# A change to a kernel

A Trainium2 kernel in raw Bass. Each change is traced through the code before it is run; then its result is given, and at the end why.

## The inputs

From the reference program:

~~~python
D_MODEL = 1024
BATCH = 1
SEQ = 512
DEPTH = 1
DEC_BATCH = 8
DEC_SEQ = 1
PAST_LEN = 4096
PAGE_SIZE = 128
MLA_HEADS = 8
MLA_NOPE = 64
MLA_ROPE = 32
MLA_V = 64
KV_RANK = 128
ROPE_THETA = 10000.0
FOX_HEADS = 8
FOX_DIM = 64
D_MIX = MLA_HEADS * MLA_V + FOX_HEADS * FOX_DIM
Q_BLOCK = 128
SPLITS = (MLA_HEADS * MLA_NOPE, MLA_HEADS * MLA_ROPE, KV_RANK, MLA_ROPE,
          FOX_HEADS * FOX_DIM, FOX_HEADS * FOX_DIM, FOX_HEADS * FOX_DIM, FOX_HEADS)
D_IN_PROJ = MLA_HEADS * (MLA_NOPE + MLA_ROPE) + KV_RANK + MLA_ROPE + 3 * FOX_HEADS * FOX_DIM + FOX_HEADS
PEER_HEADS = 8
PEER_KEYS = 128
PEER_EXPERTS = PEER_KEYS * PEER_KEYS
PEER_DKEY = 256
PEER_TOPK = 16
PEER_BLOCK = 128
NORM_EPS = 1e-6
NEG_INF = -1e30
kernel_name = 'hybrid_mla_fox_peer_step'
~~~

The reference program's inputs, by name, type and shape:

~~~text
x_prompt: float32 [1, 512, 1024]
x_sample: float32 [8, 1, 1024]
cache_mla_latent: float32 [1, 320, 128, 128]
cache_mla_kpe: float32 [1, 320, 128, 32]
cache_fox_k: float32 [1, 320, 128, 8, 64]
cache_fox_v: float32 [1, 320, 128, 8, 64]
cache_fox_logf: float32 [1, 320, 128, 8]
page_table: int32 [8, 32]
g_attn: float32 [1, 1024]
w_in: float32 [1, 1024, 2472]
b_forget: float32 [1, 8]
g_q_nope: float32 [1, 64]
g_q_pe: float32 [1, 32]
g_ckv: float32 [1, 128]
g_k_pe: float32 [1, 32]
w_ukv: float32 [1, 128, 1024]
g_k_nope: float32 [1, 64]
g_fox_q: float32 [1, 64]
g_fox_k: float32 [1, 64]
g_out_mla: float32 [1, 512]
g_out_fox: float32 [1, 512]
w_o: float32 [1, 1024, 1024]
g_ffn: float32 [1, 1024]
w_peer_q: float32 [1, 1024, 2048]
peer_sub_keys: float32 [1, 8, 2, 128, 128]
peer_u: float32 [1, 16384, 1024]
peer_v: float32 [1, 16384, 1024]
~~~

## The kernel

This version passes the check below. Parts that the changes do not touch are left out, as marked.

~~~python
from contextlib import ExitStack
import numpy as np
import concourse.bass as bass
from concourse import mybir
ALU = mybir.AluOpType
ACT = mybir.ActivationFunctionType
AX = mybir.AxisListType
F32 = mybir.dt.float32
U32 = mybir.dt.uint32
I32 = mybir.dt.int32
P = 128
D = 1024
DC = D // P
T = 512
NB = T // P
BD = 8
PAST = 4096
PAGE = 128
NPG = PAST // PAGE
H = 8
NOPE = 64
RP = 32
VD = 64
R = 128
# ... lines 25 to 28 left out
WIN = 2472
PHEADS = 8
NHP = 2 * PHEADS
# ... lines 32 to 34 left out
S_MLA = float(KM) ** -0.5
# ... lines 36 to 41 stand in the diff
GS = 456
C_ID, C_MASK, C_TRI, C_ONES, C_COS, C_SIN, C_DIM, C_IOTA, C_END = 0, 128, 256, 384, 512, 592, 672, 706, 722
E_HM, E_BT, E_B, E_VE, E_PAR, E_MOD, E_END = 0, 256, 384, 392, 1416, 1418, 1420
def build(nc, x_prompt, x_sample, w_in, w_k, w_v, w_kT, w_o, w_q, sub_keys, gains, g_cols, g_ffn, consts, dec_consts,
          pages, page_rows, kt_pool, kpe_pool, vn_pool, logf_pool, peer_u, peer_v,
          y_prompt, y_sample, lat_p, kpe_p, fk_p, fv_p, lf_p, lat_s, kpe_s, fk_s, fv_s, lf_s):
    ctx = ExitStack()
    with ctx:
        def sb(name, shape, dt=F32):
            return ctx.enter_context(nc.sbuf_tensor(name, shape, dt))
        def sem(name):
            return ctx.enter_context(nc.semaphore(name))
# ... lines 54 to 63 left out
        win = part(0, DC * WIN).rearrange("p (c n) -> p c n", c=DC)
# ... lines 65 to 75 left out
        xnT = part(172, D).rearrange("p (c t) -> p c t", c=DC)
        wk = part(176, 512)
        wv = part(178, 512)
# ... lines 79 to 81 left out
        wq = part(0, DC * 2048).rearrange("p (c n) -> p c n", c=DC)
        wo = part(64, DC * D).rearrange("p (c n) -> p c n", c=DC)
        qpT = part(128, NHP * P).rearrange("p (g t) -> p g t", g=NHP)
        skT = part(136, NHP * P).rearrange("p (g k) -> p g k", g=NHP)
        sc = part(160, 3 * NHP * P).rearrange("p (i g k) -> p i g k", i=3, g=NHP)
# ... lines 87 to 96 left out
        dcon = part(77, E_END)
# ... lines 98 to 106 left out
        wo_s = part(16, DC * D).rearrange("p (c n) -> p c n", c=DC)
        WQ_S = [160, 168, 176, 0, 8, 48, 56, 144]
# ... lines 109 to 114 stand in the diff
        xTs = part(91, 64).rearrange("p (c t) -> p c t", c=DC)
        qTs = part(91.25, 128).rearrange("p (g t) -> p g t", g=NHP)
        wvs = part(68, 512)
        xs2 = part(64, D)[0:BD, :]
# ... lines 119 to 123 left out
        lgf = dsm[:, 320:352]
# ... lines 125 to 130 stand in the diff
        gf = sb("gf", [P, D])
        con = sb("con", [P, C_END])
        gs = sb("gs", [P, GS])
        gT = sb("gT", [P, 2 * DC])
        ssa = sb("ssa", [P, 4])
        ssv = sb("ssv", [P, 34])
# ... lines 137 to 147 left out
        idxT = sb("idxT", [P, P], U32)
# ... lines 149 to 152 left out
        topi = sb("topi", [P, NHP, TOPK], U32)
        topf = sb("topf", [P, NHP, TOPK])
        mrep = sb("mrep", [P, 256])
        oneh = mrep
        cand = topi[:, :, :].rearrange("p a b -> p (a b)").bitcast(F32)
        bpos = sb("bpos", [P, 3, TOPK], U32)
# ... lines 159 to 167 stand in the diff
        sk_in = sem("sk_in")
        x_in = sem("x_in")
# ... lines 170 to 173 left out
        rows_out = sem("rows_out")
        s_rows = sem("s_rows")
# ... lines 176 to 178 left out
        xn_done = sem("xn_done")
        tr_ps = sem("tr_ps")
        xnT_done = sem("xnT_done")
        proj_ps = sem("proj_ps")
        sq_done = sem("sq_done")
        ckv_done = sem("ckv_done")
        ckv_ps = sem("ckv_ps")
        ckvT_done = sem("ckvT_done")
        kv_ps = sem("kv_ps")
        v_done = sem("v_done")
        xnT2_done = sem("xnT2_done")
        fz_done = sem("fz_done")
        fexp_done = sem("fexp_done")
        lf_done = sem("lf_done")
        c_ps = sem("c_ps")
        rp_done = sem("rp_done")
        rp_copied = sem("rp_copied")
        qk_done = sem("qk_done")
        qk_ps = sem("qk_ps")
# ... lines 198 to 204 left out
        o_ps = sem("o_ps")
        mx_done = sem("mx_done")
        mixT_done = sem("mixT_done")
        op_ps = sem("op_ps")
        xn2_done = sem("xn2_done")
        q_ps = sem("q_ps")
        q_done = sem("q_done")
        sc_ps = sem("sc_ps")
        sc_done = sem("sc_done")
        gexp_in = sem("gexp_in")
        gexp_out = sem("gexp_out")
        top_done = sem("top_done")
        idx_ps = sem("idx_ps")
        idxT_done = sem("idxT_done")
        g = [sem(f"gathered{i}") for i in range(RING)]
        u_used = sem("u_used")
        v_used = sem("v_used")
# ... lines 222 to 228 left out
        s_mT = sem("s_mT")
        s_h = sem("s_h")
        s_gT = sem("s_gT")
        ssk_in = sem("ssk_in")
        gates_done = sem("gates_done")
        oL_done = sem("oL_done")
        oLT_ps = sem("oLT_ps")
# ... lines 236 to 247 left out
        d_ps = sem("d_ps")
# ... lines 249 to 251 left out
        s_sum = sem("s_sum")
        s_op = sem("s_op")
        s_xn = sem("s_xn")
# ... lines 255 to 260 stand in the diff
        s_xb = sem("s_xb")
# ... lines 262 to 265 left out
        swo_in = sem("swo_in")
        swq_in = sem("swq_in")
# ... lines 268 to 275 left out
        pd_done = sem("pd_done")
# ... lines 277 to 282 stand in the diff
        def _(sp):
# ... lines 284 to 308 stand in the diff
                sp.dma_start(outs[2].rearrange("t (h d) -> t h d", h=H), kf[:, :, 0:FD]).then_inc(rows_out, 16)
                sp.dma_start(outs[3], V[0:n, vb, 512:1024]).then_inc(rows_out, 16)
                sp.dma_start(outs[4], lf[0:n, b, :]).then_inc(rows_out, 16)
                if b == SBLK:
                    sp.dma_start(qs_dram, Qk[0:n, :]).then_inc(s_rows, 16)
# ... lines 314 to 343 stand in the diff
                                       max_val=kt_pool.shape[0] - 1)
# ... lines 345 to 358 left out
            sp.dma_start(sqd[0:BD, 0, :], vs_dram).then_inc(v_in, 16)
# ... lines 360 to 380 stand in the diff
        @block.gpsimd
        def _(pool):
            def gather(table, index, q):
                pool.indirect_dma_start(ring[:, q % RING, :], None, table,
                                        bass.IndirectOffsetOnAxis(ap=index, axis=0)).then_inc(g[q % RING], 16)
            pool.wait_ge(rows_out, 80 * (NB + 1))
            pool.wait_ge(s_rows, 64)
            for b in range(NB):
                pool.wait_ge(top_done, b + 1)
                if b == 2:
                    pool.wait_ge(lg_in, 1)
                    for i in range(NPG):
                        pool.indirect_dma_start(LG[:, i * P:(i + 1) * P], None, logf_pool,
# ... lines 394 to 403 stand in the diff
                    if k >= RING:
                        pool.wait_ge(v_used, P * b + k - RING + 1)
                    else:
                        pool.wait_ge(u_used, P * (b + 1) + k - RING + 1)
                    gather(peer_v, idxT[:, gcol(k):gcol(k) + 1], 2 * P * b + P + k)
# ... lines 409 to 418 stand in the diff
            def step(ins):
                steps[0] += 1
                ins.then_inc(a_step, 1)
                act.wait_ge(a_step, steps[0])
            def rms(n, k):
                steps[1] += 1
# ... lines 425 to 460 stand in the diff
                nc.scalar.activation(k3[:, :, NOPE:KM], rp9[0:n, 8:9, :].to_broadcast([n, H, RP]),
# ... lines 462 to 468 stand in the diff
                    src = ps[0:kd, QKB[gi], :].rearrange("p (h t) -> p h t", h=4)
                    h0 = 4 * (gi % 4)
                    dst = QT[0:kd, h0:h0 + 4, :] if gi < 4 else KT[0:kd, h0:h0 + 4, b * P:(b + 1) * P]
                    nc.scalar.activation(dst, src, ACT.Copy).then_inc(qk_even, 1)
                w = (b + 1) * P
                def copy_pT(hh):
                    act.wait_ge(pT_ps, 16 * b + hh + 1)
                    if 16 * b + hh >= 2:
                        act.wait_ge(o_ps, 16 * b + hh - 1)
                    nc.scalar.activation(PT[:, hh % 2, 0:w], ps[:, 4 + hh % 2, 0:w],
                                         ACT.Copy).then_inc(pT_done[1], 1)
# ... lines 480 to 500 left out
            for b in range(NB):
                act.wait_ge(h_made, b + 1)
                nc.scalar.activation(xn2[:, b, :], hb[:, :], ACT.Square, accum_out=ssa[:, 3:4]).then_inc(sumsq, 1)
                rms(P, 1)
                act.wait_ge(tr_ps, NB + 1 + NB + b + 1)
                act.wait_ge(h_stored, 16 * (b + 1))
                for i in range(2):
                    last = nc.scalar.activation(hb[:, i * 512:(i + 1) * 512], ps[:, 6 + i, :], ACT.Copy)
# ... lines 509 to 528 stand in the diff
            nc.scalar.activation(qpT8[0:RP], ps[0:RP, 6, 64:128].rearrange("p (c b) -> p c b", c=8),
                                 ACT.Copy).then_inc(d_sb, 1)
            act.sem_inc(sqd_done, 2)
            act.sem_inc(abr_done, 2)
            def gelu(b):
                act.wait_ge(u_used, P * (b + 1))
                nc.scalar.activation(acc[:, :], acc[:, :], ACT.Gelu).then_inc(gelu_done, 1)
            def load_h(b):
# ... lines 537 to 543 stand in the diff
                act.dma_start(y_prompt[b * P:(b + 1) * P, :], hb[:, :]).then_inc(stored, 16)
# ... lines 545 to 594 left out
            act.wait_ge(oLT_ps, 1)
            nc.scalar.activation(oLT, ps[:, 7, 0:P], ACT.Copy).then_inc(s_sum, 1)
            act.wait_ge(dm_done, 1)
            step(nc.scalar.activation(oX[0:BD, 0:512], mxs[0:BD, 0:512], ACT.Square, accum_out=ssa[0:BD, 1:2]))
            nc.scalar.activation(oX[0:BD, 0:512], mxs[0:BD, 512:1024], ACT.Square,
# ... lines 600 to 602 left out
            nc.scalar.activation(mxs[0:BD, :], hs[0:BD, :], ACT.Square, accum_out=ssa[0:BD, 3:4]).then_inc(sumsq, 1)
            rms(BD, 1)
# ... lines 605 to 611 stand in the diff
            nc.scalar.activation(acc[:, 0:BD], acc[:, 0:BD], ACT.Gelu).then_inc(gelu_done, 1)
# ... lines 613 to 615 left out
        def _(dve):
            count = {"step": 0, "rms": 0, "ssq": 0, "sq": 0}
            V_ = nc.vector
            def step(ins):
                count["step"] += 1
                ins.then_inc(v_step, 1)
                dve.wait_ge(v_step, count["step"])
# ... lines 623 to 629 left out
            def rms_of(n, src, dim):
                count["ssq"] += 1
                dve.wait_ge(sumsq, count["ssq"])
# ... lines 633 to 636 left out
            def bc(ap, n, h, d):
# ... lines 638 to 653 stand in the diff
                                            gT[:, 4 * i:4 * i + 4].unsqueeze(2).to_broadcast([P, 4, n]), ALU.mult)
                last.then_inc(xnT_done, 1)
                count["sq"] += 1
                dve.wait_ge(sq_done, count["sq"])
# ... lines 658 to 665 left out
                step(V_.tensor_tensor(fz[0:n, 0, :], ps[0:n, 4, TAIL_F:TAIL], gs[0:n, G_BF:G_BF + H], ALU.add))
# ... lines 667 to 674 stand in the diff
                V_.tensor_scalar(rv[0:n, 8:16], rv[0:n, 8:16], S_FOX, None, ALU.mult)
# ... lines 676 to 693 left out
                step(V_.tensor_tensor(rp9[0:n, :, 0:16], rt[0:n, 0], rt[0:n, 1], ALU.subtract))
# ... lines 695 to 701 stand in the diff
                dve.wait_ge(sq_done, count["sq"])
                step(V_.tensor_reduce(ssv[0:n, 0:8], heads(sq[0:n, 0:512], n), AX.X, ALU.add))
                V_.tensor_scalar(ssv[0:n, 0:8], ssv[0:n, 0:8], 1.0 / NOPE, EPS, ALU.mult, ALU.add).then_inc(rms_in, 1)
                rms(n, 8)
# ... lines 706 to 719 stand in the diff
                    kd = KM if gi % 4 < 2 else KF
# ... lines 721 to 725 left out
                def copy_pT(hh):
                    dve.wait_ge(pT_ps, 16 * b + hh + 1)
                    if 16 * b + hh >= 2:
                        dve.wait_ge(o_ps, 16 * b + hh - 1)
# ... lines 730 to 738 left out
                dve.wait_ge(o_ps, 16 * (b + 1))
                step(V_.reciprocal(rs[:, :], rs[:, :]))
                V_.tensor_tensor(heads(mx[:, 0:512], P), heads(ps[:, 0, :], P), bc(rs[:, 0:8], P, H, VD), ALU.mult)
                V_.tensor_tensor(heads(mx[:, 512:1024], P), heads(ps[:, 1, :], P), bc(rs[:, 8:16], P, H, VD),
                                 ALU.mult).then_inc(mx_done, 1)
# ... lines 744 to 756 stand in the diff
                for i in range(2):
                    last = V_.tensor_tensor(hb[:, i * 512:(i + 1) * 512], ps[:, i, :],
                                            hb[:, i * 512:(i + 1) * 512], ALU.add)
# ... lines 760 to 769 left out
            def top_subkeys(b, scores, lo, hi):
                n = ROWS[b]
                for hp in range(lo, hi):
                    top16(topv[0:n, hp, :], topi[0:n, hp, :], scores(hp), n, P)
            def top_experts(b):
# ... lines 775 to 796 left out
                V_.tensor_copy(eidx[0:n, :], eidf[0:n, :]).then_inc(top_done, 1)
# ... lines 798 to 805 left out
            def scores_of(b):
                return lambda hp: sc[:, b % 3, hp, :]
# ... lines 808 to 814 stand in the diff
# ... lines 815 to 861 left out
            def u_phase(b, between):
                for k in range(SLOTS):
# ... lines 864 to 868 left out
                    V_.tensor_tensor_reduce(ring[:, q % RING, :], ring[:, q % RING, :], xn2[:, b, :], 1.0, 0.0,
                                            ALU.mult, ALU.add, acc[:, k:k + 1]).then_inc(u_used, 1)
# ... lines 871 to 873 left out
                if b:
                    dve.wait_ge(v_used, P * b)
                V_.tensor_copy(Wd, ps[:, 7, 0:P].rearrange("p (j c) -> p j c", j=4)).then_inc(W_done, 1)
            def add_y(b):
                dve.wait_ge(v_used, P * (b + 1))
                dve.wait_ge(h_in, 16 * (b + 1))
                for i in range(2):
                    last = V_.tensor_tensor(hb[:, i * 512:(i + 1) * 512], ps[:, i, :],
# ... lines 882 to 894 stand in the diff
                        15: [decode_queries_2]})
            top_subkeys(1, scores_of(1), 0, 16)
            top_experts(1)
            u_phase(1, {1: [lambda: add_y(0)], 2: [lambda: copy_idxT(1)]})
            top_subkeys(2, scores_of(2), 0, 16)
# ... lines 900 to 982 left out
# ... lines 983 to 1021 stand in the diff
                    for j in range(4):
                        h = 4 * (gi % 2) + j
                        o = (H * KM if fox else 0) + h * kd
                        last = T_.transpose(ps[0:kd, QKB[gi], j * P:(j + 1) * P], src[:, o:o + kd], ident)
                    last.then_inc(qk_ps, 1)
# ... lines 1027 to 1043 left out
                def values(hh):
# ... lines 1045 to 1049 left out
                    last.then_inc(o_ps, 1)
                scores(0)
                for hh in range(16):
                    if hh + 1 < 16:
                        scores(hh + 1)
                    turn(hh)
# ... lines 1056 to 1067 stand in the diff
                                         start=(c == 0), stop=(c == DC - 1))
                last.then_inc(op_ps, 1)
            def route(b):
                pe.wait_ge(xn2_done, b + 1)
                transposes(xn2[:, b, :], (6, 7), P)
                pe.wait_ge(xnT2_done, b + 1)
# ... lines 1074 to 1097 stand in the diff
            def turn_w(b):
# ... lines 1099 to 1111 stand in the diff
                                         ring[:, q % RING, 512 * i:512 * i + 512], start=(c == 0), stop=(c == 31),
                                         tile_position=(0, 32 * j), skip_group_check=True)
                    last.then_inc(v_used, 1)
# ... lines 1115 to 1121 left out
            last.then_inc(d_ps, 1)
# ... lines 1123 to 1197 left out
            with pe.Fori(0, NPG // 2) as it:
                for s in range(2):
# ... lines 1200 to 1205 left out
                    for par in range(2):
                        pe.wait_ge(k_in[par], pe.snap(it * 128 + (128 * NPG + 64 * s + 64)))
                        pe.sem_inc(p_step, 1)
                        for j in range(4):
                            T_.matmul(ps[32 * j:32 * j + 32, 4 + par, :], pTd[:, s, 32 * j:32 * j + 32],
                                      kbuf[:, par, j, 0:512], start=False, stop=True,
                                      tile_position=(0, 32 * j), skip_group_check=True)
                        for j in range(4):
                            last = T_.matmul(ps[32 * j:32 * j + 32, 6, par * P:(par + 1) * P],
                                             pTd[:, s, 32 * j:32 * j + 32], kbuf[:, par, j, 512:640],
                                             start=False, stop=True, tile_position=(0, 32 * j),
# ... lines 1217 to 1259 stand in the diff
            pe.wait_ge(selT_done, 1)
# ... lines 1261 to 1322 left out
    win = np.concatenate([cols[0], cols[4], cols[5], cols[6], cols[1], cols[2], cols[3], cols[7]], axis=1)
    ukv = w_ukv[0].reshape(R, H, NOPE + VD)
    w_k = np.ascontiguousarray(ukv[:, :, :NOPE]).reshape(R, H * NOPE)
    w_v = np.ascontiguousarray(ukv[:, :, NOPE:]).reshape(R, H * VD)
# ... lines 1327 to 1331 left out
    pages = page_table.reshape(4, 2, NPG).transpose(2, 1, 0).reshape(1, -1)
# ... lines 1333 to 1361 left out
~~~

## The check

Each version is built for the chip and then run in the instruction-level simulator with its race detector on. The run must end, and the outputs must be finite and agree with the reference within bounds. A version can fail by a data race, a semaphore race, a deadlock, NaN or inf, wrong values, a read of memory that it has not written, or a refusal by the build. The simulator fills memory that was never written with NaN and refuses most reads of bytes that still belong to an earlier tile.

## Change 1, to the kernel above

~~~diff
--- before.py
+++ after.py
@@ -36,6 +36,7 @@
 S_FOX = float(FD) ** -0.5
 NEG = -1e30
 RING = 8
+U_AHEAD = [8, 3, 3, 2]
 TAIL_QPE, TAIL_CKV, TAIL_KPE, TAIL_F = 0, 256, 384, 416
 TAIL = 424
 G_QN, G_QPE, G_CKV, G_KPE, G_KN, G_FQ, G_FK, G_BF = 0, 64, 96, 224, 256, 320, 384, 448
@@ -109,6 +110,7 @@
         wq_s = [part(k, 2048) for k in WQ_S]
         skT_s = part(152, 2048).rearrange("p (g k) -> p g k", g=NHP)
         oX = part(83, 512)
+        qrow = oX
         oL = part(85, 128)
         oLT = part(85.5, 128)
         mxs = part(87, D)
@@ -125,6 +127,7 @@
         lgi = dsm[:, 352:384].bitcast(U32)
         prow = dsm[:, 384:416].bitcast(I32)
         Wd = W32[:, :, :, :].rearrange("p j c m -> p j (c m)")[:, :, 0:1024:33]
+        SCB = [6, 7, 0, 1]
         QKB = [7, 0, 1, 2, 3, 4, 5, 6]
         hs = part(72, D)
         hb = sb("hb", [P, D])
@@ -159,9 +162,11 @@
         bposf = sb("bposf", [P, 2, TOPK])
         isel = sb("isel", [P, 2, TOPK])
         ptab = sb("ptab", [1, BD * NPG], I32)
+        idxS = sb("idxS", [P, BD], U32)
         ps = ctx.enter_context(nc.psum_tensor("ps", [P, 8, 512], F32))
         ident = con[:, C_ID:C_ID + P]
         const_in = sem("const_in")
+        const2_in = sem("const2_in")
         win_in = sem("win_in")
         wq_in = sem("wq_in")
         wo_in = sem("wo_in")
@@ -255,6 +260,8 @@
         s_tr = sem("s_tr")
         s_xT = sem("s_xT")
         s_q = sem("s_q")
+        s_qr = sem("s_qr")
+        s_qt = sem("s_qt")
         s_qT = sem("s_qT")
         s_sc = sem("s_sc")
         s_u = sem("s_u")
@@ -277,6 +284,7 @@
         block = ctx.enter_context(nc.Block())
         ROWS = [P] * NB + [BD]
         SBLK = NB
+        ORDER = [SBLK] + list(range(NB))
         def gcol(i):
             return 32 * (i % 4) + i // 4
         @block.sync
@@ -284,25 +292,24 @@
             sp.dma_start(con[:, :], consts).then_inc(const_in, 16)
             sp.dma_start(gs[:, :], gains.partition_broadcast(P)).then_inc(const_in, 16)
             sp.dma_start(gT[:, :], g_cols).then_inc(const_in, 16)
-            sp.dma_start(hb[:, :], x_prompt[0:P, :]).then_inc(x_in, 16)
+            sp.dma_start(hb[0:BD, :], x_sample).then_inc(x_in, 16)
             for c in range(DC):
                 sp.dma_start(win[:, c, :], w_in[:, c, :]).then_inc(win_in, 16)
-            sp.dma_start(wk, w_k).then_inc(const_in, 16)
-            sp.dma_start(wv, w_v).then_inc(const_in, 16)
-            sp.dma_start(gf[:, :], g_ffn.partition_broadcast(P)).then_inc(const_in, 16)
-            sp.dma_start(ptab[:, :], pages).then_inc(const_in, 16)
-            for b in range(NB + 1):
+            sp.dma_start(wk, w_k).then_inc(const2_in, 16)
+            sp.dma_start(wv, w_v).then_inc(const2_in, 16)
+            sp.dma_start(gf[:, :], g_ffn.partition_broadcast(P)).then_inc(const2_in, 16)
+            sp.dma_start(ptab[:, :], pages).then_inc(const2_in, 16)
+            for t, b in enumerate(ORDER):
                 n = ROWS[b]
-                if b + 1 <= NB:
-                    sp.wait_ge(xn_done, 2 * b + 1)
-                    nx = x_prompt[(b + 1) * P:(b + 2) * P, :] if b + 1 < NB else x_sample
-                    sp.dma_start(hb[0:ROWS[b + 1], :], nx).then_inc(x_in, 16)
+                if t < NB:
+                    sp.wait_ge(xn_done, 2 * t if t else 1)
+                    sp.dma_start(hb[:, :], x_prompt[t * P:(t + 1) * P, :]).then_inc(x_in, 16)
                 outs = ([lat_p[b * P:(b + 1) * P], kpe_p[b * P:(b + 1) * P], fk_p[b * P:(b + 1) * P],
                          fv_p[b * P:(b + 1) * P], lf_p[b * P:(b + 1) * P]] if b < NB
                         else [lat_s, kpe_s, fk_s, fv_s, lf_s])
                 vb = b if b < NB else 0
-                sp.wait_ge(qk_done, b + 1)
-                sp.wait_ge(v_done, 2 * (b + 1))
+                sp.wait_ge(qk_done, t + 1)
+                sp.wait_ge(v_done, 2 * (t + 1))
                 sp.dma_start(outs[0], ckvn[0:n, :]).then_inc(rows_out, 16)
                 sp.dma_start(outs[1], rp9[0:n, 8, :]).then_inc(rows_out, 16)
                 kf = Kk[0:n, H * KM:].rearrange("p (h d) -> p h d", h=H)
@@ -314,30 +321,32 @@
                     sp.dma_start(ks_dram, Kk[0:n, :]).then_inc(s_rows, 16)
                     sp.dma_start(vs_dram, V[0:n, 0, 512:1024]).then_inc(s_rows, 16)
                     sp.dma_start(cs_dram, ckvn[0:n, :]).then_inc(s_rows, 16)
-            sp.wait_ge(mixT_done, NB)
+                if b == NB - 1:
+                    for c in range(DC):
+                        sp.dma_start(wq[:, c, :], w_q[:, c, :]).then_inc(wq_in, 16)
+                    for c in range(3):
+                        sp.dma_start(wo[:, c, :], w_o[:, c, :]).then_inc(wo_in, 16)
+            sp.dma_start(hb[:, :], x_prompt[0:P, :]).then_inc(x_in, 16)
             sp.wait_ge(rows_out, 80 * (NB + 1))
-            sp.wait_ge(s_rows, 64)
-            for c in range(DC):
+            sp.wait_ge(qk_ps, 8 * NB)
+            sp.dma_start(skT, sub_keys).then_inc(sk_in, 16)
+            sp.wait_ge(o_ps, 16 * NB)
+            for c in range(3, DC):
                 sp.dma_start(wo[:, c, :], w_o[:, c, :]).then_inc(wo_in, 16)
-            for c in range(DC):
-                sp.dma_start(wq[:, c, :], w_q[:, c, :]).then_inc(wq_in, 16)
-            sp.dma_start(skT, sub_keys).then_inc(sk_in, 16)
             for b in range(NB):
                 if b:
-                    sp.wait_ge(q_ps, b)
-                else:
-                    sp.wait_ge(xn_done, 2 * NB + 1)
-                sp.dma_start(hb[:, :], x_prompt[b * P:(b + 1) * P, :]).then_inc(x_in, 16)
+                    sp.wait_ge(q_ps, 4 * b)
+                    sp.dma_start(hb[:, :], x_prompt[b * P:(b + 1) * P, :]).then_inc(x_in, 16)
                 sp.wait_ge(h_made, b + 1)
                 sp.dma_start(h_dram[b * P:(b + 1) * P, :], hb[:, :]).then_inc(h_stored, 16)
-            sp.wait_ge(sc_done, NB)
+            sp.wait_ge(sc_done, 4 * NB)
             sp.dma_start(dcon, dec_consts).then_inc(dec_in, 16)
             sp.dma_start(wkd, w_k).then_inc(dec_in, 16)
             sp.dma_start(wkTd, w_kT).then_inc(dec_in, 16)
             sp.dma_start(SB[0:BD, 0:QW], qs_dram).then_inc(dec_in, 16)
             sp.dma_start(SA[0:BD, 0:QW], ks_dram).then_inc(dec_in, 16)
             sp.dma_start(prow, page_rows).then_inc(dec_in, 16)
-            sp.wait_ge(const_in, 16 * 7)
+            sp.wait_ge(const2_in, 16 * 4)
             def load_unit(i, par, keys):
                 for j in range(4):
                     pg = sp.value_load(ptab[0:1, bass.ds(i * 8 + (par * 4 + j), 1)], min_val=0,
@@ -360,21 +369,22 @@
             sp.dma_start(sqd[0:BD, 1, 0:R], cs_dram).then_inc(v_in, 16)
             sp.dma_start(wvs, w_v).then_inc(v_in, 16)
             sp.wait_ge(soft_exp, 1)
+            sp.wait_ge(top_done, NB)
+            for c in range(DC):
+                sp.dma_start(wo_s[:, c, :], w_o[:, c, :]).then_inc(swo_in, 16)
+            for c in (0, 1, 2, 7):
+                sp.dma_start(wq_s[c], w_q[:, c, :]).then_inc(swq_in, 16)
             with sp.Fori(0, NPG) as i:
                 for par in range(2):
                     sp.wait_ge(k_used, sp.snap(2 * i + (2 * NPG + par - 1)))
                     sp.sem_inc(l_step, 1)
                     load_unit(i, par, False)
-            for c in range(DC):
-                sp.dma_start(wo_s[:, c, :], w_o[:, c, :]).then_inc(swo_in, 16)
-            sp.wait_ge(u_used, P * NB)
-            for c in (0, 1, 2, 7):
-                sp.dma_start(wq_s[c], w_q[:, c, :]).then_inc(swq_in, 16)
-            sp.dma_start(skT_s, sub_keys).then_inc(ssk_in, 16)
             sp.wait_ge(k_used, 4 * NPG)
             sp.dma_start(hs[0:BD, :], x_sample).then_inc(sx_in, 16)
             for c in (3, 4, 5, 6):
                 sp.dma_start(wq_s[c], w_q[:, c, :]).then_inc(swq_in, 16)
+            sp.wait_ge(u_used, P * NB)
+            sp.dma_start(skT_s, sub_keys).then_inc(ssk_in, 16)
             sp.wait_ge(rows_out, 80 * (NB + 1))
             sp.wait_ge(h_stored, 16 * NB)
             sp.wait_ge(stored, 16 * (NB + 1))
@@ -394,10 +404,10 @@
                                                 bass.IndirectOffsetOnAxis(ap=lgi[:, i:i + 1], axis=0)
                                                 ).then_inc(lg_gathered, 16)
                 for k in range(SLOTS):
-                    if k >= RING:
-                        pool.wait_ge(u_used, P * b + k - RING + 1)
-                    elif b:
-                        pool.wait_ge(v_used, P * b + k - RING + 1)
+                    if b:
+                        pool.wait_ge(v_used, P * b + min(k - RING + 1, 0))
+                    if k >= U_AHEAD[b]:
+                        pool.wait_ge(u_used, P * b + k - U_AHEAD[b] + 1)
                     gather(peer_u, eidx[:, k:k + 1], 2 * P * b + k)
                 pool.wait_ge(idxT_done, b + 1)
                 for k in range(P):
@@ -409,10 +419,10 @@
             pool.wait_ge(idxT_done, NB + 1)
             for k in range(BD):
                 pool.wait_ge(v_used, P * NB + k - RING + 1)
-                gather(peer_u, idxT[:, k:k + 1], 2 * P * NB + k)
+                gather(peer_u, idxS[:, k:k + 1], 2 * P * NB + k)
             for k in range(BD):
                 pool.wait_ge(s_u, k + 1)
-                gather(peer_v, idxT[:, k:k + 1], 2 * P * NB + BD + k)
+                gather(peer_v, idxS[:, k:k + 1], 2 * P * NB + BD + k)
         @block.scalar
         def _(act):
             steps = [0, 0, 0]
@@ -425,36 +435,36 @@
                 act.wait_ge(rms_in, steps[1])
                 step(nc.scalar.activation(lnv[0:n, 0:k], ssv[0:n, 0:k], ACT.Ln))
                 nc.scalar.activation(r0v[0:n, 0:k], lnv[0:n, 0:k], ACT.Exp, scale=-0.5).then_inc(rms_out, 1)
-            act.wait_ge(const_in, 16 * 7)
-            for b in range(NB + 1):
+            for t, b in enumerate(ORDER):
                 n = ROWS[b]
                 vb = b if b < NB else 0
-                act.wait_ge(x_in, 16 * (b + 1))
-                if 0 < b:
-                    act.wait_ge(mixT_done, b)
+                act.wait_ge(x_in, 16 * (t + 1))
+                if t > 1:
+                    act.wait_ge(mixT_done, t - 1)
                 nc.scalar.activation(sq[0:n, 0:D], hb[0:n, :], ACT.Square,
                                      accum_out=ssa[0:n, 0:1]).then_inc(sumsq, 1)
                 rms(n, 1)
                 for i, m in ((0, 512), (1, 512), (2, 512), (4, 416)):
-                    act.wait_ge(proj_ps, 5 * b + i + 1)
+                    act.wait_ge(proj_ps, 5 * t + i + 1)
                     if i == 0:
                         act.wait_ge(rms_out, steps[1])
                     o = min(i, 3) * 512
                     last = nc.scalar.activation(sq[0:n, o:o + m], ps[0:n, i, 0:m], ACT.Square)
                 last.then_inc(sq_done, 1)
-                if b == SBLK:
-                    act.wait_ge(rows_out, 80 * b)
+                if b == 0:
+                    act.wait_ge(rows_out, 80)
+                    act.wait_ge(s_rows, 64)
                 nc.scalar.activation(V[0:n, vb, 512:1024], ps[0:n, 3, :], ACT.Copy).then_inc(v_done, 1)
                 rms(n, 34)
-                act.wait_ge(fz_done, b + 1)
+                act.wait_ge(fz_done, t + 1)
                 step(nc.scalar.activation(fz[0:n, 2, :], fz[0:n, 1, :], ACT.Exp, scale=-1.0))
                 nc.scalar.activation(fz[0:n, 3, :], fz[0:n, 2, :], ACT.Ln, bias=1.0).then_inc(fexp_done, 1)
-                act.wait_ge(ckv_ps, b + 1)
+                act.wait_ge(ckv_ps, t + 1)
                 nc.scalar.activation(ckvT[:, 0:n], ps[:, 7, 0:n], ACT.Copy).then_inc(ckvT_done, 1)
-                act.wait_ge(kv_ps, b + 1)
+                act.wait_ge(kv_ps, t + 1)
                 nc.scalar.activation(sq[0:n, 0:512], ps[0:n, 5, :], ACT.Square).then_inc(sq_done, 1)
                 nc.scalar.activation(V[0:n, vb, 0:512], ps[0:n, 6, :], ACT.Copy).then_inc(v_done, 1)
-                act.wait_ge(rp_done, b + 1)
+                act.wait_ge(rp_done, t + 1)
                 q3 = Qk[0:n, 0:H * KM].rearrange("p (h d) -> p h d", h=H)
                 k3 = Kk[0:n, 0:H * KM].rearrange("p (h d) -> p h d", h=H)
                 nc.scalar.activation(q3[:, :, NOPE:KM], rp9[0:n, 0:8, :], ACT.Copy)
@@ -462,7 +472,7 @@
                                      ACT.Copy).then_inc(rp_copied, 1)
                 rms(n, 8)
                 if b == SBLK:
-                    break
+                    continue
                 for gi in range(0, 8, 2):
                     act.wait_ge(qk_ps, 8 * b + gi + 1)
                     kd = KM if gi % 4 < 2 else KF
@@ -509,20 +519,23 @@
                 last.then_inc(xnT2_done, 1)
                 if b == 1:
                     gate_exp(0)
-                act.wait_ge(q_ps, b + 1)
-                if b:
-                    act.wait_ge(sc_ps, b)
-                for i in range(4):
-                    last = nc.scalar.activation(qpT[:, 4 * i:4 * i + 4, :], ps[:, 2 + i, :]
-                                                .rearrange("p (g t) -> p g t", g=4), ACT.Copy)
-                last.then_inc(q_done, 1)
-                act.wait_ge(sc_ps, b + 1)
-                if b == 3:
-                    act.wait_ge(top_done, 1)
-                for i, bank in enumerate((6, 7, 0, 1)):
-                    last = nc.scalar.activation(sc[:, b % 3, 4 * i:4 * i + 4, :], ps[:, bank, :]
-                                                .rearrange("p (g t) -> p g t", g=4), ACT.Copy)
-                last.then_inc(sc_done, 1)
+                def copy_queries(i):
+                    act.wait_ge(q_ps, 4 * b + i + 1)
+                    if b:
+                        act.wait_ge(sc_ps, 4 * b - 3 + i)
+                    nc.scalar.activation(qpT[:, 4 * i:4 * i + 4, :], ps[:, 2 + i, :]
+                                         .rearrange("p (g t) -> p g t", g=4), ACT.Copy).then_inc(q_done, 1)
+                def copy_scores(i):
+                    act.wait_ge(sc_ps, 4 * b + i + 1)
+                    if b == 3 and i == 0:
+                        act.wait_ge(top_done, 1)
+                    nc.scalar.activation(sc[:, b % 3, 4 * i:4 * i + 4, :], ps[:, SCB[i], :]
+                                         .rearrange("p (g t) -> p g t", g=4), ACT.Copy).then_inc(sc_done, 1)
+                copy_queries(0)
+                for i in range(1, 4):
+                    copy_queries(i)
+                    copy_scores(i - 1)
+                copy_scores(3)
             act.wait_ge(dq_done, 1)
             act.wait_ge(d_ps, 1)
             nc.scalar.activation(qTd, ps[:, 6, 0:64].rearrange("p (c b) -> p c b", c=8), ACT.Copy)
@@ -537,7 +550,7 @@
                 if b:
                     act.wait_ge(stored, 16 * b)
                 else:
-                    act.wait_ge(q_ps, NB)
+                    act.wait_ge(q_ps, 4 * NB)
                 act.dma_start(hb[:, :], h_dram[b * P:(b + 1) * P, :]).then_inc(h_in, 16)
             def store_y(b):
                 act.wait_ge(y_done, b + 1)
@@ -605,7 +618,11 @@
             act.wait_ge(s_tr, 2)
             nc.scalar.activation(xTs, ps[:, 7, 0:64].rearrange("p (c t) -> p c t", c=DC), ACT.Copy).then_inc(s_xT, 1)
             act.wait_ge(s_q, 1)
-            nc.scalar.activation(qTs, ps[:, 6, 0:128].rearrange("p (c t) -> p c t", c=NHP), ACT.Copy).then_inc(s_qT, 1)
+            for j in range(4):
+                last = nc.scalar.activation(qrow[32 * j:32 * j + BD, :], ps[32 * j:32 * j + BD, 6, :], ACT.Copy)
+            last.then_inc(s_qr, 1)
+            act.wait_ge(s_qt, 1)
+            nc.scalar.activation(qTs, ps[:, 7, 0:128].rearrange("p (c t) -> p c t", c=NHP), ACT.Copy).then_inc(s_qT, 1)
             gate_exp(4)
             store_y(3)
             act.wait_ge(s_u, BD)
@@ -638,16 +655,16 @@
                 return ap.unsqueeze(2).to_broadcast([n, h, d])
             def gb(a, n, h, d):
                 return gs[0:n, a:a + d].unsqueeze(1).to_broadcast([n, h, d])
-            dve.wait_ge(const_in, 16 * 7)
+            dve.wait_ge(const_in, 16 * 3)
             q3f = Qk[:, H * KM:].rearrange("p (h d) -> p h d", h=H)
             k3f = Kk[:, H * KM:].rearrange("p (h d) -> p h d", h=H)
             V_.memset(q3f[:, :, FD:FD + 1], 1.0)
             step(V_.memset(k3f[:, :, FD + 1:FD + 2], 1.0))
-            for b in range(NB + 1):
+            for t, b in enumerate(ORDER):
                 n = ROWS[b]
                 rms_of(n, ssa[0:n, 0:1], D)
                 V_.tensor_scalar(mx[0:n, :], hb[0:n, :], rv[0:n, 0:1], None, ALU.mult).then_inc(xn_done, 1)
-                dve.wait_ge(tr_ps, (b + 1) + min(b, NB))
+                dve.wait_ge(tr_ps, 2 * t if t else 1)
                 for i in range(2):
                     last = V_.tensor_tensor(xnT[:, 4 * i:4 * i + 4, 0:n],
                                             ps[:, 5 + i, 0:4 * n].rearrange("p (c t) -> p c t", c=4),
@@ -667,8 +684,10 @@
                 V_.scalar_tensor_tensor(fz[0:n, 1, :], fz[0:n, 0, :], -1.0, fz[0:n, 0, :], ALU.mult,
                                         ALU.max).then_inc(fz_done, 1)
                 rms(n, 34)
-                if b:
-                    dve.wait_ge(rows_out, 80 * b)
+                if t:
+                    dve.wait_ge(rows_out, 80 * t)
+                if t == 1:
+                    dve.wait_ge(s_rows, 64)
                 V_.scalar_tensor_tensor(ckvn[0:n, :], ps[0:n, 4, TAIL_CKV:TAIL_KPE], rv[0:n, 32:33],
                                         gs[0:n, G_CKV:G_CKV + R], ALU.mult, ALU.mult).then_inc(ckv_done, 1)
                 V_.tensor_scalar(rv[0:n, 0:8], rv[0:n, 0:8], S_MLA, None, ALU.mult)
@@ -695,7 +714,7 @@
                 V_.tensor_tensor(rt[0:n, 0], x1, sin, ALU.mult)
                 step(V_.tensor_tensor(rt[0:n, 1], x2, cos, ALU.mult))
                 V_.tensor_tensor(rp9[0:n, :, 16:32], rt[0:n, 0], rt[0:n, 1], ALU.add).then_inc(rp_done, 1)
-                dve.wait_ge(fexp_done, b + 1)
+                dve.wait_ge(fexp_done, t + 1)
                 V_.scalar_tensor_tensor(lf[0:n, b, :], fz[0:n, 0, :], 0.0, fz[0:n, 3, :], ALU.min,
                                         ALU.subtract).then_inc(lf_done, 1)
                 count["sq"] += 1
@@ -706,14 +725,14 @@
                 step(V_.tensor_tensor(k3[:, :, 0:NOPE], heads(ps[0:n, 5, :], n), bc(rv[0:n, 0:8], n, H, NOPE), ALU.mult))
                 step(V_.tensor_tensor(k3[:, :, 0:NOPE], k3[:, :, 0:NOPE], gb(G_KN, n, H, NOPE), ALU.mult))
                 if b == SBLK:
-                    dve.wait_ge(rp_copied, b + 1)
+                    dve.wait_ge(rp_copied, t + 1)
                     V_.memset(q3f[0:n, :, FD + 1:FD + 2], 0.0)
                     V_.memset(k3f[0:n, :, FD:FD + 1], 0.0).then_inc(qk_done, 1)
-                    break
+                    continue
                 dve.wait_ge(c_ps, b + 1)
                 cc = ps[:, 7, 256:256 + H].unsqueeze(2)
                 V_.tensor_copy(q3f[:, :, FD + 1:FD + 2], cc)
-                dve.wait_ge(rp_copied, b + 1)
+                dve.wait_ge(rp_copied, t + 1)
                 V_.tensor_scalar(k3f[:, :, FD:FD + 1], cc, -1.0, None, ALU.mult).then_inc(qk_done, 1)
                 for gi in range(1, 8, 2):
                     dve.wait_ge(qk_ps, 8 * b + gi + 1)
@@ -744,13 +763,14 @@
                 rms_of(P, ssa[:, 1:3], 512)
                 V_.tensor_scalar(mx[:, 0:512], mx[:, 0:512], rv[:, 0:1], None, ALU.mult)
                 V_.tensor_scalar(mx[:, 512:1024], mx[:, 512:1024], rv[:, 1:2], None, ALU.mult).then_inc(xn_done, 1)
-                dve.wait_ge(tr_ps, 2 * (b + 1))
+                dve.wait_ge(tr_ps, 2 * t + 1)
                 for i in range(2):
                     last = V_.tensor_tensor(mixT[:, b, 4 * i:4 * i + 4, :],
                                             ps[:, 6 + i, :].rearrange("p (c t) -> p c t", c=4),
                                             gT[:, DC + 4 * i:DC + 4 * i + 4].unsqueeze(2).to_broadcast([P, 4, P]),
                                             ALU.mult)
                 last.then_inc(mixT_done, 1)
+            dve.wait_ge(const2_in, 16 * 4)
             def norm2(b):
                 dve.wait_ge(op_ps, b + 1)
                 dve.wait_ge(x_in, 16 * (NB + 1 + b + 1))
@@ -808,7 +828,7 @@
             def copy_idxT(b):
                 n = ROWS[b]
                 dve.wait_ge(idx_ps, b + 1)
-                V_.tensor_copy(idxT[:, 0:n], ps[:, 7, 0:n]).then_inc(idxT_done, 1)
+                V_.tensor_copy((idxT if b < NB else idxS)[:, 0:n], ps[:, 7, 0:n]).then_inc(idxT_done, 1)
             def decode_queries_1():
                 dve.wait_ge(dec_in, 96)
                 sc1 = SR[0:BD, 0:16 * KM]
@@ -882,13 +902,13 @@
                                             hb[:, i * 512:(i + 1) * 512], ALU.add)
                 last.then_inc(y_done, 1)
             def zero_W():
-                dve.wait_ge(sc_ps, NB)
+                dve.wait_ge(sc_ps, 4 * NB)
                 step(V_.memset(W32[:, :, :, :].rearrange("p j c m -> p (j c m)"), 0.0))
             norm2(0)
-            dve.wait_ge(sc_done, 1)
-            top_subkeys(0, scores_of(0), 0, 8)
+            for i in range(4):
+                dve.wait_ge(sc_done, i + 1)
+                top_subkeys(0, scores_of(0), 4 * i, 4 * i + 4)
             norm2(1)
-            top_subkeys(0, scores_of(0), 8, 16)
             top_experts(0)
             norm2(2)
             u_phase(0, {4: [lambda: norm2(3)], 11: [lambda: copy_idxT(0), zero_W], 13: [decode_queries_1],
@@ -983,39 +1003,47 @@
         @block.tensor
         def _(pe):
             T_ = nc.tensor
-            pe.wait_ge(const_in, 16 * 7)
+            pe.wait_ge(const_in, 16 * 3)
             def transposes(src, banks, n):
                 for c in range(DC):
                     last = T_.transpose(ps[:, banks[c // 4], (c % 4) * n:(c % 4) * n + n],
                                         src[0:n, c * P:(c + 1) * P], ident[0:n, 0:n])
                 last.then_inc(tr_ps, 1)
-            for b in range(NB + 1):
+            for t, b in enumerate(ORDER):
                 n = ROWS[b]
-                pe.wait_ge(xn_done, b + 1 + min(b, NB))
+                pe.wait_ge(xn_done, 2 * t if t else 1)
                 transposes(mx, (5, 6), n)
-                pe.wait_ge(xnT_done, b + 1)
-                for i in range(5):
+                pe.wait_ge(xnT_done, t + 1)
+                def project_in(i, c):
                     w = 512 if i < 4 else TAIL
+                    ins = T_.matmul(ps[0:n, i, 0:w], xnT[:, c, 0:n], win[:, c, 512 * i:512 * i + w],
+                                    start=(c == 0), stop=(c == DC - 1))
+                    if c == DC - 1:
+                        ins.then_inc(proj_ps, 1)
+                if t == 0:
                     for c in range(DC):
-                        if b == 0 and i == 0:
-                            pe.wait_ge(win_in, 16 * DC)
-                        last = T_.matmul(ps[0:n, i, 0:w], xnT[:, c, 0:n], win[:, c, 512 * i:512 * i + w],
-                                         start=(c == 0), stop=(c == DC - 1))
-                    last.then_inc(proj_ps, 1)
-                pe.wait_ge(ckv_done, b + 1)
+                        pe.wait_ge(win_in, 16 * (c + 1))
+                        for i in range(5):
+                            project_in(i, c)
+                    pe.wait_ge(const2_in, 16 * 4)
+                else:
+                    for i in range(5):
+                        for c in range(DC):
+                            project_in(i, c)
+                pe.wait_ge(ckv_done, t + 1)
                 T_.transpose(ps[:, 7, 0:n], ckvn[0:n, :], ident[0:n, 0:n]).then_inc(ckv_ps, 1)
-                pe.wait_ge(ckvT_done, b + 1)
+                pe.wait_ge(ckvT_done, t + 1)
                 T_.matmul(ps[0:n, 5, :], ckvT[:, 0:n], wk, start=True, stop=True)
                 T_.matmul(ps[0:n, 6, :], ckvT[:, 0:n], wv, start=True, stop=True).then_inc(kv_ps, 1)
                 if b == SBLK:
-                    break
-                pe.wait_ge(lf_done, b + 1)
+                    continue
+                pe.wait_ge(lf_done, t + 1)
                 for a in range(b + 1):
                     lhs = con[:, C_TRI:C_TRI + P] if a == b else con[:, C_ONES:C_ONES + P]
                     last = T_.matmul(ps[:, 7, 256:256 + H], lhs, lf[:, a, :], start=(a == 0), stop=(a == b))
                 last.then_inc(c_ps, 1)
-                pe.wait_ge(qk_done, b + 1)
-                pe.wait_ge(v_done, 2 * (b + 1))
+                pe.wait_ge(qk_done, t + 1)
+                pe.wait_ge(v_done, 2 * (t + 1))
                 for gi in range(8):
                     kd, fox = (KM, 0) if gi % 4 < 2 else (KF, 1)
                     src = Qk if gi < 4 else Kk
@@ -1056,12 +1084,12 @@
                     if hh:
                         values(hh - 1)
                 values(15)
-                pe.wait_ge(xn_done, 2 * (b + 1))
+                pe.wait_ge(xn_done, 2 * t + 1)
                 transposes(mx, (6, 7), P)
             pe.wait_ge(wo_in, 16 * DC)
             def project(b):
                 if b:
-                    pe.wait_ge(sc_done, b)
+                    pe.wait_ge(sc_done, 4 * b)
                 for i in range(2):
                     for c in range(DC):
                         last = T_.matmul(ps[:, i, :], mixT[:, b, c, :], wo[:, c, 512 * i:512 * i + 512],
@@ -1074,24 +1102,31 @@
                 if b == 0:
                     pe.wait_ge(wq_in, 16 * DC)
                     pe.wait_ge(sk_in, 16)
-                for hp in range(NHP):
-                    for c in range(DC):
-                        last = T_.matmul(ps[:, 2 + hp // 4, P * (hp % 4):P * (hp % 4) + P],
-                                         wq[:, c, P * hp:P * hp + P], hb[:, c * P:(c + 1) * P],
-                                         start=(c == 0), stop=(c == DC - 1))
-                last.then_inc(q_ps, 1)
-                pe.wait_ge(q_done, b + 1)
-                for hp in range(NHP):
-                    last = T_.matmul(ps[:, (6, 7, 0, 1)[hp // 4], P * (hp % 4):P * (hp % 4) + P], qpT[:, hp, :],
-                                     skT[:, hp, :], start=True, stop=True)
-                last.then_inc(sc_ps, 1)
+                def queries(i):
+                    for hp in range(4 * i, 4 * i + 4):
+                        for c in range(DC):
+                            last = T_.matmul(ps[:, 2 + i, P * (hp % 4):P * (hp % 4) + P],
+                                             wq[:, c, P * hp:P * hp + P], hb[:, c * P:(c + 1) * P],
+                                             start=(c == 0), stop=(c == DC - 1))
+                    last.then_inc(q_ps, 1)
+                def subkey_scores(i):
+                    pe.wait_ge(q_done, 4 * b + i + 1)
+                    for hp in range(4 * i, 4 * i + 4):
+                        last = T_.matmul(ps[:, SCB[i], P * (hp % 4):P * (hp % 4) + P], qpT[:, hp, :],
+                                         skT[:, hp, :], start=True, stop=True)
+                    last.then_inc(sc_ps, 1)
+                queries(0)
+                for i in range(1, 4):
+                    queries(i)
+                    subkey_scores(i - 1)
+                subkey_scores(3)
             for b in range(NB):
                 project(b)
                 route(b)
             def turn_idx(b):
                 n = ROWS[b]
                 pe.wait_ge(top_done, b + 1)
-                pe.wait_ge(sc_done, NB)
+                pe.wait_ge(sc_done, 4 * NB)
                 if b:
                     pe.wait_ge(W_done, b)
                 T_.transpose(ps[:, 7, 0:n], eidf[0:n, :], ident[0:n, 0:n]).then_inc(idx_ps, 1)
@@ -1099,13 +1134,15 @@
                 pe.wait_ge(w_done, b + 1)
                 pe.wait_ge(idxT_done, b + 1)
                 T_.transpose(ps[:, 7, 0:P], acc[:, :], ident).then_inc(w_ps, 1)
-            def v_phase(b):
+            def v_phase(b, between={}):
                 pe.wait_ge(W_done, b + 1)
                 if b:
                     pe.wait_ge(y_done, b)
                 for k in range(P):
                     q = 2 * P * b + P + k
                     c, j = k // 4, k % 4
+                    if k in between:
+                        between[k]()
                     pe.wait_ge(g[q % RING], 16 * (q // RING + 1))
                     for i in range(2):
                         last = T_.matmul(ps[32 * j:32 * j + 32, i, :], W32[:, j, c, :],
@@ -1217,43 +1254,57 @@
                                              skip_group_check=True)
                         last.then_inc(k_used, 1)
             turn_w(3)
-            v_phase(3)
-            pe.wait_ge(oL_done, 1)
-            T_.transpose(ps[:, 7, 0:P], oL, ident).then_inc(oLT_ps, 1)
-            pe.wait_ge(s_sum, 1)
-            T_.matmul(ps[0:BD, 2, :], dcon[:, E_B:E_B + BD], oX, start=True, stop=True)
-            for h in range(H):
-                last = T_.matmul(ps[0:BD, 3, VD * h:VD * h + VD], oLT[:, 8 + h::16], wvs[:, VD * h:VD * h + VD],
-                                 start=True, stop=True)
-            last.then_inc(d_ps, 1)
-            pe.wait_ge(s_xn, 1)
-            for c in range(DC):
-                last = T_.transpose(ps[:, 7, 8 * c:8 * c + 8], mxs[0:BD, c * P:(c + 1) * P], ident[0:BD, 0:BD])
-            last.then_inc(s_tr, 1)
-            pe.wait_ge(s_mT, 1)
-            pe.wait_ge(swo_in, 16 * DC)
-            for i in range(2):
+            def turn_latents():
+                pe.wait_ge(oL_done, 1)
+                T_.transpose(ps[:, 7, 0:P], oL, ident).then_inc(oLT_ps, 1)
+            def heads_by_token():
+                pe.wait_ge(s_sum, 1)
+                T_.matmul(ps[0:BD, 2, :], dcon[:, E_B:E_B + BD], oX, start=True, stop=True)
+                for h in range(H):
+                    last = T_.matmul(ps[0:BD, 3, VD * h:VD * h + VD], oLT[:, 8 + h::16], wvs[:, VD * h:VD * h + VD],
+                                     start=True, stop=True)
+                last.then_inc(d_ps, 1)
+            def turn_s(rows, count):
+                pe.wait_ge(s_xn, count)
                 for c in range(DC):
-                    last = T_.matmul(ps[0:BD, 2 + i, :], xTs[:, c, :], wo_s[:, c, 512 * i:512 * i + 512],
-                                     start=(c == 0), stop=(c == DC - 1))
-            last.then_inc(s_op, 1)
-            pe.wait_ge(s_xn, 2)
-            for c in range(DC):
-                last = T_.transpose(ps[:, 7, 8 * c:8 * c + 8], xs2[:, c * P:(c + 1) * P], ident[0:BD, 0:BD])
-            last.then_inc(s_tr, 1)
-            pe.wait_ge(s_xT, 1)
-            pe.wait_ge(swq_in, 16 * DC)
-            for hp in range(NHP):
-                for c in range(DC):
-                    last = T_.matmul(ps[:, 6, 8 * hp:8 * hp + 8], wq_s[c][:, P * hp:P * hp + P], xTs[:, c, :],
-                                     start=(c == 0), stop=(c == DC - 1))
-            last.then_inc(s_q, 1)
-            pe.wait_ge(s_qT, 1)
-            pe.wait_ge(ssk_in, 16)
-            for hp in range(NHP):
-                last = T_.matmul(ps[0:BD, 2 + hp // 4, P * (hp % 4):P * (hp % 4) + P], qTs[:, hp, :],
-                                 skT_s[:, hp, :], start=True, stop=True)
-            last.then_inc(s_sc, 1)
+                    last = T_.transpose(ps[:, 7, 8 * c:8 * c + 8], rows[:, c * P:(c + 1) * P], ident[0:BD, 0:BD])
+                last.then_inc(s_tr, 1)
+            def project_s():
+                pe.wait_ge(s_mT, 1)
+                pe.wait_ge(swo_in, 16 * DC)
+                for i in range(2):
+                    for c in range(DC):
+                        last = T_.matmul(ps[0:BD, 2 + i, :], xTs[:, c, :], wo_s[:, c, 512 * i:512 * i + 512],
+                                         start=(c == 0), stop=(c == DC - 1))
+                last.then_inc(s_op, 1)
+            def queries_s(lo, hi):
+                if lo == 0:
+                    pe.wait_ge(s_xT, 1)
+                    pe.wait_ge(swq_in, 16 * DC)
+                for c in range(lo, hi):
+                    for j in range(4):
+                        last = T_.matmul(ps[32 * j:32 * j + BD, 6, :], xTs[:, c, :], wq_s[c][:, 512 * j:512 * j + 512],
+                                         start=(c == 0), stop=(c == DC - 1), tile_position=(0, 32 * j),
+                                         skip_group_check=True)
+                if hi == DC:
+                    last.then_inc(s_q, 1)
+            def turn_queries_s():
+                pe.wait_ge(s_qr, 1)
+                for hp in range(NHP):
+                    j = hp // 4
+                    last = T_.transpose(ps[:, 7, 8 * hp:8 * hp + 8], qrow[32 * j:32 * j + BD, P * (hp % 4):P * (hp % 4) + P],
+                                        ident[32 * j:32 * j + BD, 32 * j:32 * j + BD])
+                last.then_inc(s_qt, 1)
+            def scores_s():
+                pe.wait_ge(s_qT, 1)
+                pe.wait_ge(ssk_in, 16)
+                for hp in range(NHP):
+                    last = T_.matmul(ps[0:BD, 2 + hp // 4, P * (hp % 4):P * (hp % 4) + P], qTs[:, hp, :],
+                                     skT_s[:, hp, :], start=True, stop=True)
+                last.then_inc(s_sc, 1)
+            v_phase(3, {4: turn_latents, 8: heads_by_token, 16: lambda: turn_s(mxs[0:BD, :], 1), 22: project_s,
+                        32: lambda: turn_s(xs2, 2), 40: lambda: queries_s(0, 4), 42: lambda: queries_s(4, 8),
+                        48: turn_queries_s, 54: scores_s})
             pe.wait_ge(gates_done, NB + 1)
             T_.transpose(ps[:, 7, 8:16], gate[0:BD, 0, :], ident[0:BD, 0:BD])
             turn_idx(SBLK)
~~~

### Trace

1. Hunks in order.
 - Constants: `U_AHEAD`, `qrow = oX`, `SCB`, `idxS` [128, 8], semaphores `const2_in`, `s_qr`, `s_qt`, and `ORDER` = [4, 0, 1, 2, 3].
 - Sync: sample rows load first. `const_in` is split 3 + 4. `x_in`, `xn_done`, `qk_done`, `v_done` count by `t`. `wq`, three chunks of `wo`, and `skT` load earlier. `wo_s`, `wq_s` and `skT_s` loads move.
 - Gpsimd: u-gathers are throttled by `U_AHEAD`, and the sample gathers read `idxS`.
 - Scalar: waits count by `t`; `break` becomes `continue`; query and score copies go bank by bank; `qrow` copies and the `qTs` source (bank 7) are new.
 - Vector: waits count by `t`; `const2_in` wait; `copy_idxT` target; `sc_done` by quarters.
 - Tensor: at t=0 the projection runs c outermost with a `win_in` wait per chunk. Queries and scores are quartered. The sample tail moves inside `v_phase(3)`, using banks 2, 3, 6, 7.

2. Counts by `t`. `tr_ps` gains 1 at t=0, then 2 per turn (input rows, mixed rows). At t=1 the input turn makes 2 and the mixed turn 3; `2 * t if t else 1` gives 2 and `2 * t + 1` gives 3. At t=4 they are 8 and 9. `xn_done` runs the same way. `norm2`'s transposes continue from 9, and the unchanged `NB + 1 + NB + b + 1` gives 10 at b=0. These agree.

3. `hb` loads. At t=0 the sync queue waits `xn_done` 1, then loads prompt block 0. At t=3 it waits 6 and loads block 3. `x_in` reaches 5 loads; the one after the loop is the sixth, and `norm2(0)` waits 16 * 6. Is `hb` free for the sixth? `qk_done` 5 is behind the Vector `xn_done` operation, through `tr_ps` and `xnT_done`, so it is. Only one `x_in` load is in flight at each wait.

4. Sample first. V[0:8, 0, 512:] is written at t=0 and overwritten at t=1. Scalar closes this with `act.wait_ge(rows_out, 80)` and `act.wait_ge(s_rows, 64)`. On Vector, `ckvn`, `Qk`, `Kk` and `rp9` are rewritten after `rows_out` 80*t and, at t=1, `s_rows` 64. The sample's zeros in columns FD+1 of `q3f` and FD of `k3f` are replaced by `cc` and `-cc` in every prompt block. No stale zero remains.

5. Bank 6 at t=1: PE skips its `v_done` wait at t=0 through `continue`, then transposes into banks 5 and 6. Scalar's read of bank 6 precedes `rp_copied` in its strict FIFO; Vector waits `rp_copied` 1 before finishing t=0, and PE waits `xn_done` 2 after that. Ordered.

6. Input constants. Sync issues `con`, `gs`, `gT` on `const_in`; readers wait 48, the whole total. `const2_in` carries `wk`, `wv`, `gf`, `ptab`, and readers wait 64, again the whole total. A full total can be met only when all the transfers have landed. Both close.

7. `win_in`. The writers are unchanged:
 `for c in range(DC): sp.dma_start(win[:, c, :], w_in[:, c, :]).then_inc(win_in, 16)`.
 Nothing waits between these eight DMAs, so they are in flight together and share one semaphore that ends at 128. The former reader waited `16 * DC` = 128. The new reader is
 `for c in range(DC): pe.wait_ge(win_in, 16 * (c + 1))`, followed by five matmuls on `win[:, c, ...]`.

8. First trip, c=0: the wait is for 16. Does 16 mean that chunk 0 has landed? Each 128-partition DMA spreads over 16 engines, and each engine adds 1 when its own share is written. Suppose 15 engines finish chunk 0 and one of them also finishes its share of chunk 1: the count is 16 while eight partitions of chunk 0 are still missing. The Trainium skill's DMA page describes exactly this: two DMAs in flight sharing a semaphore let `sem >= 16*(k+1)` pass before DMA k has landed, and stale partitions were observed.

9. Middle trip, c=3: the wait for 64 can be met by increments of chunks 0 to 7 in many mixes. Last trip, c=7: 128 is the total and is sound. So seven of the eight waits can be met by different increments. Does another semaphore stand in? PE has waited `const_in` 48, `xn_done` 1 and `xnT_done` 1 before this; none covers `win`. `x_in` covers only `hb`, issued earlier. Being on the same sync queue does not help, because the page states that completion is not FIFO per issuing engine. The suspicion stands.

10. Is the rest of that projection legal? Banks 0 to 4 hold five open groups, one per bank, each started at c=0. Distinct banks keep the zero regions apart. This part is fine.

11. Weight prefetch. `wq` covers 0 to 64 KiB and `wo` chunks 0 to 2 cover 64 to 76, all inside `win` (to 77.25). They follow `qk_done` 5, which follows the last projection. `skT` and `wo` chunks 3 to 7 wait `qk_ps` 32 and `o_ps` 64; the owners of 77.25 to 96 and 136 to 144 are in left-out lines and cannot be checked. The waits on `wq_in` and `wo_in` are full totals.

12. Routing. `copy_queries(i)` waits `sc_ps` 4b-3+i: at b=1, i=0 that is 1, the first score group that reads `qpT` quarter 0. `subkey_scores(i)` waits `q_done` 4b+i+1. At b=1, queries into bank 2 follow `project(1)`, which waits `sc_done` 4. Matching counts.

13. Ring. At b=1 and k=3 the u-gather waits `u_used` 129, tighter than the slot needs; for k under 8 `v_used` 128+k-7 protects slots, and later 128. Slot semaphores `g` are one per slot. The sample uses `idxS`, written by `copy_idxT(4)` before `idxT_done` 5.

14. Tail in `v_phase(3)`. Value matmuls use banks 0 and 1, inserted work banks 2, 3, 6, 7. `queries_s` writes 8 rows in each quadrant of bank 6, and Scalar copies exactly those rows into `qrow`. Transposes use 8x8 identity blocks at the same start partitions. Whether Vector makes `oL_done` and `s_xn` before `add_y(3)` is in left-out lines, so a cycle there cannot be settled.

15. Weighing. The `win_in` waits come at t=0, before any other doubtful place, and the ambiguity is in the program itself, since eight unordered DMAs feed one counter with partial waits. A data race on `win` is the consequence, but the direct defect is a wait that different increments can satisfy. The forecast is a semaphore race at `pe.wait_ge(win_in, 16 * (c + 1))`.

Verdict before the run: it fails with a semaphore race (chance of passing: 14 in 100).

### Result

The version failed with a semaphore race.

~~~text
SemaphoreRace: PE (I-10630) waits for semaphore $102 win_in >= 16, which can be met by SP (I-56) (incremented it to 16) and also by SP (I-63) (incremented it to 128): on hardware the wait may pass after either.
~~~

## Trying a fix

Steps 7 to 9 found this fault. The message's I-56 (to 16) and I-63 (to 128) are increments by the eight unordered `win` loads; PE's I-10630 is the c=0 wait. Each chunk needs its own semaphore, waited to its full 16.

~~~diff
--- before.py
+++ after.py
@@ -168,5 +168,5 @@
         const_in = sem("const_in")
         const2_in = sem("const2_in")
-        win_in = sem("win_in")
+        win_in = [sem(f"win_in{c}") for c in range(DC)]
         wq_in = sem("wq_in")
         wo_in = sem("wo_in")
@@ -295,5 +295,5 @@
             sp.dma_start(hb[0:BD, :], x_sample).then_inc(x_in, 16)
             for c in range(DC):
-                sp.dma_start(win[:, c, :], w_in[:, c, :]).then_inc(win_in, 16)
+                sp.dma_start(win[:, c, :], w_in[:, c, :]).then_inc(win_in[c], 16)
             sp.dma_start(wk, w_k).then_inc(const2_in, 16)
             sp.dma_start(wv, w_v).then_inc(const2_in, 16)
@@ -1023,5 +1023,5 @@
                 if t == 0:
                     for c in range(DC):
-                        pe.wait_ge(win_in, 16 * (c + 1))
+                        pe.wait_ge(win_in[c], 16)
                         for i in range(5):
                             project_in(i, c)
~~~

Each semaphore now receives one load, so 16 means that this chunk has landed, and the eight waits together order all of `win` before its later reuse. The projection stays chunk by chunk. Seven more semaphores are taken; the printed declarations likely leave room. The other printed partial totals appear ordered. The larger risk is a second fault in the moved sample tail or the earlier loads, whose neighbours are partly left out. Chance of passing: 66 in 100.

The patched version failed with a data race.

~~~text
PsumBankConflict: PSUM bank conflict (core 0): PE WRITE(ps) and the earlier PE WRITE(ps) both use PSUM bank 7, partitions 0-31, and nothing orders them: the earlier instruction is PE instruction #5817 and engine PE is only synchronized with PE instructions through #5801. PSUM collision: two Tensor Engine matmuls from different row tiles (stationary operands at SBUF partitions 0 and 32, tiling mode 32x128) write the same PSUM bank quadrant (partitions 0-127 and 0-127) without ordering. The PE array runs different row tiles of one tiling mode concurrently; on trn2 this is NRT error 1004 (PSUM_COLLISION) at 4 or more fp32 columns per matmul and silently wrong sums at 1-2 columns. Order the two with a semaphore wait, or put them on different banks. (neuron-cc's scheduler fences such pairs, in a pass concourse does not run; Tile serializes the accesses to each PSUM bank.)
[cut]
~~~

### A second try, on top of the first

The first fault is gone; a second one that it hid now shows, which step 14 passed over. The message, cut at its end, names two PE writes to bank 7, from stationary operands at partitions 0 and 32, with PE ordered only through #5801 and the earlier write at #5817. In `turn_queries_s` the stationary slice `qrow[32 * j:32 * j + BD, ...]` moves to the next row tile after every four `hp`, while all sixteen transposes write `ps[:, 7, ...]`. Their only wait, `s_qr`, stands before the loop. The change's transpose loop set this off. The boundaries into 64 and 96 have the same gap. PE needs a completion wait at each boundary; counting the groups on `s_qt` supplies it and keeps the layout of bank 7, so Scalar must wait for 4.

~~~diff
--- before.py
+++ after.py
@@ -622,5 +622,5 @@
                 last = nc.scalar.activation(qrow[32 * j:32 * j + BD, :], ps[32 * j:32 * j + BD, 6, :], ACT.Copy)
             last.then_inc(s_qr, 1)
-            act.wait_ge(s_qt, 1)
+            act.wait_ge(s_qt, 4)
             nc.scalar.activation(qTs, ps[:, 7, 0:128].rearrange("p (c t) -> p c t", c=NHP), ACT.Copy).then_inc(s_qT, 1)
             gate_exp(4)
@@ -1293,7 +1293,10 @@
                 for hp in range(NHP):
                     j = hp // 4
+                    if hp and hp % 4 == 0:
+                        pe.wait_ge(s_qt, j)
                     last = T_.transpose(ps[:, 7, 8 * hp:8 * hp + 8], qrow[32 * j:32 * j + BD, P * (hp % 4):P * (hp % 4) + P],
                                         ident[32 * j:32 * j + BD, 32 * j:32 * j + BD])
-                last.then_inc(s_qt, 1)
+                    if hp % 4 == 3:
+                        last.then_inc(s_qt, 1)
             def scores_s():
                 pe.wait_ge(s_qT, 1)
~~~

PE waits for counts 1, 2 and 3 before the tiles at partitions 32, 64 and 96, and Scalar reads bank 7 only after count 4. Each PE wait needs only an earlier PE transpose, so no cycle arises, and each later increment follows that wait. No semaphore is added. The other inserted matmuls keep one row tile per bank. What remains is a hidden fault in the last scores or in aliases of left-out lines, though the run already got far. Chance of passing: 80 in 100.

The patched version passed the check.

The pass confirms both repairs in the simulator; the patched version was not run on a chip. They cure the two faults. The `win_in` list gave way to the second message, and the pass covers the two patches together. The waits at the three row-tile boundaries give up the overlap of the transpose groups, which bank 7 does not allow. The chunk-by-chunk projection and the 8-row transposes stay, and the printed lines show no other place to mend. The first forecast guessed at the semaphore room from declarations partly left out; the build accepted it.

## Why change 1 failed

Rule one: a count fed by DMAs in flight together proves a given load only at the full total. It comes from the checker's message and the Trainium skill's DMA page, which reports stale partitions on trn2 in that case. Before the change PE waited for `16 * DC`, the sum of all, ahead of every matmul on `win`, so the mix of increments did not matter. A chip could read stale `win` rows; that was not run for this kernel.

Rule two: two TensorE writes from different row tiles of one tiling mode may not be in flight together in one bank and quadrant, because queue order does not keep them apart. The second message states it, and the Trainium skill's PSUM page reports the same collision on trn2: error 1004, or silently wrong sums for narrow outputs. Each 8-column output covers all 128 partitions of bank 7, so the groups meet in each quadrant. Before the change the query matmuls used the full 128 rows and wrote `qTs`'s source directly, so no row tile changed within that bank.

The trace in hindsight. The forecast of a semaphore race was right. Steps 7 to 9 decided it: unordered loads, one counter, partial waits, and no other semaphore covering `win`. Step 14's "inserted work banks 2, 3, 6, 7" is false, and step 1's "using banks 2, 3, 6, 7" likewise: `scores_s` writes `2 + hp // 4` for hp 0 to 15, so banks 2 to 5, and the set is 2 to 7. Step 14 also looked at the start partitions of the 8x8 identity blocks without asking what four row tiles in one bank mean, so the trace named no second fault; the first try's run showed it. Step 14's question about a cycle and step 11's about unseen buffer owners rested on left-out lines. The patched version shows no failure there in the simulator, which settles nothing about a chip.

To carry over. When one wait for a total is split into waits per chunk, check whether the DMAs that feed the counter can be in flight together; if so, only the full total of those in flight is safe, unless each chunk gets its own semaphore or a wait for the earlier load stands before the next is issued. When small TensorE operands start at different 32-partition blocks, check also that their outputs do not meet in one PSUM bank and quadrant, or that a wait stands between them.
